# A change to a kernel

A Trainium2 kernel in raw Bass. Each change is traced through the code before it is run; then its result is given, and at the end why.

## The inputs

From the reference program:

~~~python
D_MODEL = 2048
BATCH = 1
SEQ = 256
DEPTH = 1
DEC_BATCH = 8
DEC_SEQ = 4
PAST_LEN = 2048
PAGE_SIZE = 128
MIX_WIDTH = D_MODEL
GLA_WIDTH = MIX_WIDTH // 2
GLA_HEADS = 4
GLA_DV = GLA_WIDTH // GLA_HEADS
GLA_DK = GLA_DV // 2
GLA_GATE_RANK = 16
GLA_TAU = 16.0
GLA_CHUNK = 16
MOBA_WIDTH = MIX_WIDTH - GLA_WIDTH
MOBA_HEADS = 8
MOBA_DH = MOBA_WIDTH // MOBA_HEADS
MOBA_BLOCK = 256
MOBA_TOPK = 3
MOBA_QBLOCK = 16
PEER_HEADS = 8
PEER_NKEYS = 128
PEER_EXPERTS = PEER_NKEYS * PEER_NKEYS
PEER_TOPK = 16
PEER_QDIM = 128
PEER_TOKEN_BLOCK = 128
PLE_DIM = 256
RMS_EPS = 1e-6
IN_WIDTHS = (GLA_HEADS * GLA_DK, GLA_HEADS * GLA_DK, GLA_WIDTH, GLA_WIDTH, GLA_GATE_RANK,
             MOBA_WIDTH, MOBA_WIDTH, MOBA_WIDTH)
IN_TOTAL = sum(IN_WIDTHS)
kernel_name = 'hymba_gla_moba_peer_decode_step'
_drawn_inputs = setup_inputs
def setup_inputs(seed: int = 0) -> dict:
    key = jax.random.key(seed)
    ks = jax.random.split(key, 24)
    n_pages = PAST_LEN // PAGE_SIZE
    n_used = DEC_BATCH * n_pages
    n_phys = n_used + (n_used + 3) // 4
    D = D_MODEL
    gla_k = GLA_HEADS * GLA_DK
    def nrm(k, shape, s=1.0):
        return s * jax.random.normal(k, shape, jnp.float32)
    return {
        'x_prompt': nrm(ks[0], (BATCH, SEQ, D)),
        'x_sample': nrm(ks[1], (DEC_BATCH, DEC_SEQ, D)),
        'cache_k': nrm(ks[2], (DEPTH, n_phys, PAGE_SIZE, MOBA_HEADS, MOBA_DH)),
        'cache_v': nrm(ks[3], (DEPTH, n_phys, PAGE_SIZE, MOBA_HEADS, MOBA_DH)),
        'state_gla': nrm(ks[4], (DEPTH, DEC_BATCH, GLA_HEADS, GLA_DK, GLA_DV)),
        'page_table': jax.random.permutation(ks[5], n_phys)[:n_used].reshape(DEC_BATCH, n_pages).astype(jnp.int32),
        'p_prompt': nrm(ks[6], (DEPTH, BATCH, SEQ, PLE_DIM)),
        'p_sample': nrm(ks[7], (DEPTH, DEC_BATCH, DEC_SEQ, PLE_DIM)),
        'g_mix': 1.0 + nrm(ks[8], (DEPTH, D), 0.1),
        'w_in': nrm(ks[9], (DEPTH, D, IN_TOTAL), D ** -0.5),
        'w_gate_up': nrm(ks[10], (DEPTH, GLA_GATE_RANK, gla_k), GLA_GATE_RANK ** -0.5),
        'b_gate': nrm(ks[11], (DEPTH, gla_k), 0.1),
        'g_gla_out': 1.0 + nrm(ks[12], (DEPTH, GLA_DV), 0.1),
        'w_out': nrm(ks[13], (DEPTH, MIX_WIDTH, D), MIX_WIDTH ** -0.5),
        'g_ffn': 1.0 + nrm(ks[14], (DEPTH, D), 0.1),
        'w_peer_q': nrm(ks[15], (DEPTH, D, PEER_HEADS * PEER_QDIM), D ** -0.5),
        'peer_sub_keys': nrm(ks[16], (DEPTH, PEER_HEADS, 2, PEER_NKEYS, PEER_QDIM // 2), (PEER_QDIM // 2) ** -0.5),
        'peer_u': nrm(ks[17], (DEPTH, PEER_EXPERTS, D), D ** -0.5),
        'peer_v': nrm(ks[18], (DEPTH, PEER_EXPERTS, D), PEER_HEADS ** -0.5),
        'w_ple_gate': nrm(ks[19], (DEPTH, D, D), D ** -0.5),
        'w_ple_proj': nrm(ks[20], (DEPTH, PLE_DIM, D), PLE_DIM ** -0.5),
        'g_final': 1.0 + nrm(ks[21], (D,), 0.1),
    }
def setup_inputs(seed=0):
    import zlib
    import numpy as np
    out = dict(_drawn_inputs(seed))
    spreads = {}
    factors = {}
    for name, (base, spread) in spreads.items():
        noise = np.random.default_rng([zlib.crc32(name.encode()), seed]).standard_normal(out[name].shape)
        drawn = base * np.exp(spread * noise) if base else spread * noise
        out[name] = __import__('jax').numpy.asarray(drawn.astype(out[name].dtype))
    for name, factor in factors.items():
        out[name] = (out[name] * factor).astype(out[name].dtype)
    return out
~~~

## The kernel

This version passes the check below. Parts that the changes do not touch are left out, as marked.

~~~python
from contextlib import ExitStack
import numpy as np
import concourse.bass as bass
from concourse import mybir
F32 = mybir.dt.float32
I32 = mybir.dt.int32
U32 = mybir.dt.uint32
ALU = mybir.AluOpType
ACT = mybir.ActivationFunctionType
AX = mybir.AxisListType
P = 128
D = 2048
KT = D // P
T = 256
DB, TQ = 8, 4
TS = DB * TQ
N = T + TS
# ... lines 18 to 20 left out
GH, GDK, GDV = 4, 128, 256
MH, DH = 8, 128
RANK = 16
PH, PK, PKEYS = 8, 16, 128
# ... lines 25 to 29 left out
LOW = -3e38
SCALE = float(DH) ** -0.5
QG, KG, RG, VG, QM, KM, VM = 0, 4, 8, 16, 24, 32, 40
# ... lines 33 to 39 stand in the diff
WS = WT + KT * RANK
UNITS = 8
# ... lines 42 to 49 left out
LEVELS = (1, 2, 3, 4, 5, 6, 7)
NCONST = 11
ZW = 32
class Link:
    def __init__(self, eng, sem):
        self.eng, self.sem, self.n, self.turn, self.per = eng, sem, 0, None, 0
# ... lines 56 to 62 left out
        self.turn, self.per, self.first = turn, per, self.n
# ... lines 64 to 66 left out
        self.turn = None
def program(nc, A, O):
    ctx = ExitStack()
    with ctx:
        def sb(name, shape, dt=F32):
            return ctx.enter_context(nc.sbuf_tensor(name, shape, dt))
        def sem(name):
            return ctx.enter_context(nc.semaphore(name))
        xT = sb("xT", [P, KT, N])
        aT = sb("aT", [P, KT, N])
        wring = sb("wring", [P, SLOTS, WS])
        big = sb("big", [P, 28160])
        ident = sb("ident", [P, P])
# ... lines 80 to 92 left out
        qe = sb("qe", [P, GH, TS])
        tokb = sb("tokb", [TS, DB])
        fold = sb("fold", [P, TS])
        proj = big[:, 0:NIN * N].rearrange("p (j n) -> p j n", n=N)
        vnat = big[:, NIN * N:NIN * N + 3 * D].rearrange("p (t c) -> p t c", c=D)
        kept = ([vnat[:, t, i * 512:(i + 1) * 512] for t in range(3) for i in range(2)] +
                [subk[:, :, :].rearrange("p h k -> p (h k)")[:, i * 512:(i + 1) * 512] for i in range(2)])
        flatx = xT[:, :, :].rearrange("p k n -> p (k n)")
# ... lines 101 to 115 stand in the diff
        vmflat = big[:, VM * N:VM * N + 2 * 1024]
        vpage = ([kflat[:, r * 1024:(r + 1) * 1024] for r in range(8)] + [vmflat[:, r * 1024:(r + 1) * 1024] for r in range(2)] +
                 [states[:, r, :] for r in (1, 2)])
        gstate = [kflat[:, i * 1024:(i + 1) * 1024] for i in range(2)]
        vb = [kflat[0:TS, (2 + i) * 1024:(3 + i) * 1024] for i in range(2)]
        kend = kflat[:, 4096:4096 + 3 * 512].rearrange("p (t c) -> p t c", c=512)
        kendT = kflat[:, 5632:5632 + GH * N].rearrange("p (h n) -> p h n", n=N)
# ... lines 123 to 216 left out
        wgu = st[:, 512:1024]
        ps = ctx.enter_context(nc.psum_tensor("ps", [P, 8, 512], F32))
        epsc = small[:, 20:21]
        def sems(text):
            return [sem(n) for n in text.split()]
        subk_in = sem("subk_in")
# ... lines 223 to 229 stand in the diff
        ones_set, eps_set, gmix_in, raw_set = sems("ones_set eps_set gmix_in raw_set")
        squares, sum_sq, roots, normed, y_ready = sems("squares sum_sq roots normed y_ready")
        sq_added, emb_mm, emb_out = sems("sq_added emb_mm emb_out")
        z_done, z_out, gate_mm, gate_out, loga_ln = sems("z_done z_out gate_mm gate_out loga_ln")
        vt_done, vt_out = sems("vt_done vt_out")
        exps_in, exps_out = sems("exps_in exps_out")
        lev_in, lev_mm, lev_out = sems("lev_in lev_mm lev_out")
        kend_in, kexp_out, kend_t, kend_out = sems("kend_in kexp_out kend_t kend_out")
        og_mm, og_out, gs_mm, gs_out = sems("og_mm og_out gs_mm gs_out")
        state_in = [sem(f"state_in{i}") for i in range(2)]
        state_out, states_gone, vb_done, state_mm, state_new = sems("state_out states_gone vb_done state_mm state_new")
        og_sq, og_ssum, og_rt, silu_done, og_done = sems("og_sq og_ssum og_rt silu_done og_done")
        pb_done, pq_mm, pq_s, pe_done, pp_done, pt_mm, pt_out, po_mm, po_out = sems(
            "pb_done pq_mm pq_s pe_done pp_done pt_mm pt_out po_mm po_out")
        k_in = [sem(f"k_in{i}") for i in range(4)]
        v_in = [sem(f"v_in{i}") for i in range(3)]
        k_free, v_free = sems("k_free v_free")
        kept_in, own_mm = sems("kept_in own_mm")
        qp_done, sc_out, sx_done, rden_done, pT_mm, pT_out, pv_done, so_out, sot_mm, sot_out, onat_out, onat_mm = sems(
            "qp_done sc_out sx_done rden_done pT_mm pT_out pv_done so_out sot_mm sot_out onat_out onat_mm")
        bsum_mm, sel_in, sel_mm, max_in, max_mm, top_in, top_mm, den_mm = sems(
            "bsum_mm sel_in sel_mm max_in max_mm top_in top_mm den_mm")
        query_mm, query_out, score_mm, score_out, cn_mm, cn_out = sems("query_mm query_out score_mm score_out cn_mm cn_out")
        u_in = [sem(f"u_in{k}") for k in range(UR)]
        vt_in = [sem(f"vt_in{k}") for k in range(VR)]
        top_done, exp_done, late_idx, u_read, gelu_done, coef_done = sems("top_done exp_done late_idx u_read gelu_done coef_done")
        diag_set, pe_units, yn_out, yt_mm, yt_out = sems("diag_set pe_units yn_out yt_mm yt_out")
        sig_done, gate_done, el_done, sqr_done, ssq_mm, tile_mm = sems("sig_done gate_done el_done sqr_done ssq_mm tile_mm")
        pass_in = [sem(f"pass_in{k}") for k in range(3)]
# ... lines 259 to 266 stand in the diff
        HS_OUT, HST_MM, HST_OUT, GATES_MM, GATES_OUT, HS_NEW, HS_SQ, SS_MM, SS_OUT, YS_READY = range(1, 11)
# ... lines 268 to 275 stand in the diff
        turns = NU // UNITS
        heads = 2 * PH
# ... lines 278 to 286 left out
        def _(sp):
# ... lines 288 to 292 left out
            sp.dma_start(gmix[:, :], A["g_mix"]).then_inc(gmix_in, 16)
            for k in range(SLOTS):
                sp.dma_start(wring[:, k, 0:WT], A["w_in"][k + NIN - NMO, :, :]).then_inc(w_in[k], 16)
            for dst, src in consts:
                sp.dma_start(dst, src).then_inc(const_in, 16)
            def weights(turn, width, src, first):
                for k in range(SLOTS):
                    sp.wait_ge(w_slots_free, (turn + first) * SLOTS + k + 1)
                    sp.dma_start(wring[:, k, 0:width], src[bass.ds(turn * SLOTS + k, 1), :, :]
                                 .rearrange("a p w -> p (a w)")).then_inc(w_in[k], 16)
            def k_pages(group, ring):
                for pg in range(4):
                    page = sp.value_load(pages[0:1, bass.ds(group * 4 + pg, 1)], min_val=0, max_val=n_pages - 1)
                    sp.dma_start(kpage[ring * 4 + pg],
                                 A["kT"][bass.ds(page, 1), :, :].rearrange("a p c -> p (a c)")).then_inc(k_in[ring], 16)
            def v_pages(group):
# ... lines 309 to 313 left out
                    sp.wait_ge(v_free, group - 2)
                for pg in range(4):
# ... lines 316 to 325 stand in the diff
                             .rearrange("a p w -> p (a w)")).then_inc(w_in[k], 16)
            moba_weights(1, 0)
# ... lines 328 to 340 left out
            for dst, src in ((sbias, "sbias"), (sown, "sown"), (rows, "rows"), (torows, "torows"), (alike, "alike"), (spread, "spread")):
                sp.dma_start(dst, A[src]).then_inc(attn_in, 16)
            with sp.Fori(2, NMO // SLOTS - 1) as i:
                for k in range(SLOTS):
                    for c in range(2):
                        if c:
                            moba_weights(i + 1, k)
                        sp.wait_ge(k_free, i * 8 + (2 * k + c - 15))
# ... lines 349 to 387 stand in the diff
            with sp.Fori(1, NOUT // SLOTS) as i:
                weights(i, WT, A["w_out"], W_OUT)
            for h in range(NPQ):
                if h < 2:
                    sp.wait_ge(w_slots_free, NMO + NOUT + h + 1)
                else:
                    sp.wait_ge(query_mm, h - 1)
                sp.dma_start(wring[:, h % 2, 0:WT], A["w_pq"][h, :, :]).then_inc(w_in[h % 2], 16)
# ... lines 396 to 398 left out
            sp.dma_start(pleT, A["pleT"]).then_inc(ple_in, 16)
            sp.wait_ge(top_done, tops.index(heads + PH - 1) + 1)
            for k in range(2):
                sp.dma_start(pnat[k], A["w_pp"][:, k, :]).then_inc(ple_in, 16)
            sp.dma_start(gfins, A["g_fins"]).then_inc(ple_in, 16)
            sp.dma_start(alike2, A["alike"]).then_inc(ple_in, 16)
# ... lines 405 to 481 left out
        def _(act):
# ... lines 483 to 493 left out
            def value_out(m):
# ... lines 495 to 497 left out
                act.activation(vnat[0:n, t, (2 * (m < 6) + q) * 512:(2 * (m < 6) + q + 1) * 512], ps[0:n, vbank[m], :], ACT.Copy).then_inc(vt_out, 1)
# ... lines 499 to 505 left out
            act.activation(zT, ps[:, 6, 0:N], ACT.Copy).then_inc(z_out, 1)
# ... lines 507 to 511 left out
            act.wait_ge(gate_out, GH)
            own(act.activation(ek, eq, ACT.Abs))
            own(act.activation(ek, ek, ACT.Exp, scale=-1.0))
            act.activation(ek, ek, ACT.Ln, bias=1.0).then_inc(loga_ln, 1)
            act.wait_ge(banks_free, 2 * SLOTS)
            with act.Fori(1, NMO // SLOTS) as i:
# ... lines 518 to 527 stand in the diff
                act.activation(sownp, sownp, ACT.Exp, bias=small[0:TS, 16:17], accum_out=small[0:TS, 19:20]).then_inc(sx_done, 1)
            def probabilities_out(b):
                act.wait_ge(pT_mm, b + 1)
# ... lines 531 to 544 stand in the diff
            act.activation(ebend[:, :, :], cumb[:, :, T + TQ - 1:N:TQ], ACT.Exp).then_inc(kexp_out, 1)
            def decays(m):
                n = N if m < 2 else T
                act.wait_ge(exps_in, m + 1)
                act.activation(eq[:, :, 0:n], dist_e[:, :, 0:n], ACT.Relu, scale=-1.0)
                own(act.activation(ek[:, :, 0:n], dist_e[:, :, 0:n], ACT.Relu))
                act.activation(eq[:, :, 0:n], eq[:, :, 0:n], ACT.Exp, scale=-1.0)
                act.activation(ek[:, :, 0:n], ek[:, :, 0:n], ACT.Exp, scale=-1.0).then_inc(exps_out, 1)
            def prompt_exps(h):
                s = h % 2
                if h >= 2:
                    act.wait_ge(pq_s, h - 1)
                act.activation(pbias[s], pdist, ACT.Copy, scale=2.0 ** (-8.0 * (h + 1) / MH)).then_inc(pb_done, 1)
                act.wait_ge(pq_s, h + 1)
                for q, (lo, n) in enumerate(((0, P), (P, 2 * P))):
                    act.activation(pprob[s][:, lo:lo + n], pprob[s][:, lo:lo + n], ACT.Exp, bias=small[:, 4 * s + q:4 * s + q + 1],
                                   accum_out=small[:, 8 + 4 * s + q:9 + 4 * s + q]).then_inc(pe_done, 1)
            def prompt_copies(h):
                act.wait_ge(pt_mm, h + 1)
# ... lines 564 to 570 stand in the diff
                    for t, (lo, n) in enumerate(TT):
                        act.wait_ge(kend_t, t + 1)
                        act.activation(kend[0:n, t, :], ps[0:n, 4 + t, :], ACT.Copy).then_inc(kend_out, 1)
# ... lines 574 to 580 stand in the diff
            for h in range(GH):
                act.wait_ge(og_ssum, h + 1)
                act.activation(ek[:, h, :], ps[:, 6 + h % 2, 0:N], ACT.Sqrt, bias=epsc, scale=1.0 / GDV).then_inc(og_rt, 1)
            root(2)
            act.wait_ge(gs_mm, 1)
            own(act.activation(gsp[:, 0:512], ps[:, 4, :], ACT.Copy))
            act.activation(gsp[:, 512:1024], ps[:, 5, :], ACT.Copy).then_inc(gs_out, 1)
            def query_copied(h):
                act.wait_ge(query_mm, h + 1)
                act.activation(qpT[:, h, :], ps[:, h % 2, 0:N], ACT.Copy).then_inc(query_out, 1)
            def scores_copied(h):
                act.wait_ge(score_mm, h + 1)
                for hf in range(2):
                    act.activation(scores01[:, h, :, hf, :], ps[:, 2 + 2 * (h % 2) + hf, 0:2 * P].rearrange("p (t k) -> p t k", k=P),
                                   ACT.Copy).then_inc(score_out, 1)
            def turned(t):
                for q in range(4):
                    act.wait_ge(cn_mm, 4 * t + q + 1)
                    act.activation(cnat[:, t, q * 512:(q + 1) * 512], ps[:, 4 + q, :], ACT.Copy).then_inc(cn_out, 1)
# ... lines 600 to 687 left out
            act.activation(hs, ps[:, 0, :], ACT.Copy).then_inc(sample_step, 1)
            act.wait_ge(sample_step, HST_MM)
            act.activation(hsT, ps[:, 1, :], ACT.Copy).then_inc(sample_step, 1)
# ... lines 691 to 694 left out
            act.wait_ge(sample_step, SS_MM)
            act.activation(ssum, ps[:, 1, 0:1], ACT.Sqrt, bias=epsc, scale=1.0 / D).then_inc(sample_step, 1)
# ... lines 697 to 703 stand in the diff
                pe.matmul(ps[:, 7, 0:N], ones[:, :], rstd[:, :], start=True, stop=True).then_inc(sum_sq, 1)
            def tiles(i, first, rhs, normed_first=None):
                for k in range(SLOTS):
                    pe.wait_ge(w_in[k], (i + first + 1) * 16)
# ... lines 708 to 713 left out
                    mm.then_inc(w_slots_free, 1)
            for k in range(SLOTS):
# ... lines 716 to 718 left out
                pe.wait_ge(w_in[k], 16)
# ... lines 720 to 726 left out
            for kt in range(KT):
                c = kt % 4
                mm = pe.matmul(ps[c * ZW:(c + 1) * ZW, 6, 0:N], wz[:, kt, :], aT[:, kt, :], start=(kt < 4), stop=(kt >= KT - 4),
                               tile_position=(0, c * ZW), skip_group_check=True)
# ... lines 731 to 760 left out
            def turn_value(m):
                t, q = (m % 6) // 2, m % 2
                lo, n = TT[t]
                if m >= 4:
                    pe.wait_ge(vt_out, m - 3)
                for f in range(4):
                    mm = pe.transpose(ps[0:n, vbank[m], f * P:(f + 1) * P], proj[:, (VM if m < 6 else VG) + 4 * q + f, lo:lo + n], ident[:, :])
                mm.then_inc(vt_done, 1)
# ... lines 769 to 772 left out
            def own_scores(b):
                pe.wait_ge(qp_done, DB + b + 1)
                if b:
                    pe.wait_ge(pT_out, 2 * b)
                for h in range(MH):
                    mm = pe.matmul(ps[0:TS, 5, 2 * TS:3 * TS], qpad[:, h * TS:(h + 1) * TS], proj[:, KM + h, T:N], start=(h == 0), stop=(h == MH - 1))
                mm.then_inc(own_mm, 1)
            def block_sums(b):
                pe.wait_ge(kept_in, b + 3)
                if b:
                    pe.wait_ge(rden_done, b)
                for a in range(2):
                    mm = pe.matmul(ps[0:TS, 2, a:NBLK:2], rowpair[a], psums[:, b * NG:(b + 1) * NG], start=True, stop=True)
                mm.then_inc(bsum_mm, 1)
            def masks_back(b):
                pe.wait_ge(sel_in, b + 1)
                for a in range(2):
                    mm = pe.matmul(ps[:, 2, 0:NG], torows[:, a * P:(a + 1) * P], s8[:, 40 + a:48:2], start=(a == 0), stop=(a == 1))
                mm.then_inc(sel_mm, 1)
            def row_maxima(b):
                pe.wait_ge(max_in, b + 1)
                for j in range(4):
                    mm = pe.matmul(ps[0:TS, 2, j:j + 1], rowof[j], psum8[:, 4:5], start=True, stop=True)
                mm.then_inc(max_mm, 1)
            def maximum_back(b):
                pe.wait_ge(top_in, b + 1)
                pe.matmul(ps[:, 2, 0:1], torows[:, 2 * P:3 * P], s8[:, 48:49], start=True, stop=True).then_inc(top_mm, 1)
            def turn(b):
                pe.wait_ge(sx_done, 2 * b + 2)
                then_plain(pe)
                for g in range(NG):
                    pe.transpose(ps[:, 4, g * P:(g + 1) * P], kept[b][:, g * PAGE:(g + 1) * PAGE], ident[:, :])
# ... lines 805 to 817 stand in the diff
            def values(b, g):
                if g == 0:
                    pe.wait_ge(pT_out, 2 * b + 2)
                    if b:
                        pe.wait_ge(so_out, 2 * b)
                pe.wait_ge(v_in[(4 * b + g) % 3], ((4 * b + g) // 3 + 1) * 64)
                for c in range(2):
                    for j in range(4):
                        mm = pe.matmul(ps[j * TS:(j + 1) * TS, 6 + c, :], sprobT[:, g * P + j * TS:g * P + (j + 1) * TS],
                                       vpage[4 * ((4 * b + g) % 3) + j][:, c * 512:(c + 1) * 512], start=(g == 0), stop=(g == NG - 1 and j != 2 + c),
                                       tile_position=(0, j * TS))
                mm.then_inc(v_free, 1)
                if g == NG - 1:
                    for c in range(2):
                        j = 2 + c
                        mm = pe.matmul(ps[j * TS:(j + 1) * TS, 6 + c, :], sownT, vnat[0:TS, 2, 1024 + c * 512:1024 + (c + 1) * 512],
                                       start=False, stop=True, tile_position=(0, j * TS))
                    mm.then_inc(pv_done, 1)
            def own_heads(b):
                pe.wait_ge(so_out, 2 * b + 2)
                for c in range(2):
# ... lines 839 to 881 stand in the diff
                               start=True, stop=True)
            mm.then_inc(onat_mm, 1)
            pe.wait_ge(sot_out, 1)
            def level(m):
                pe.wait_ge(lev_in, m + 1)
                q_, k_ = (qs, ks) if m else (proj[:, QG:QG + 4, :], proj[:, KG:KG + 4, :])
# ... lines 888 to 895 left out
                if m <= 2:
                    for h in range(GH):
                        mm = pe.matmul(ps[0:TS, 2, h * TS:(h + 1) * TS], k_[:, h, T:N], q_[:, h, T:N], start=True, stop=True)
                mm.then_inc(lev_mm, 1)
            def request_state(b):
                pe.wait_ge(state_in[b % 2], (b // 2 + 1) * 16)
# ... lines 902 to 910 stand in the diff
                mm.then_inc(state_mm, 1)
            def prompt_scores(h):
                if h:
                    pe.wait_ge(pq_s, h)
                pe.matmul(ps[:, 6, 0:P], proj[:, QM + h, 0:P], proj[:, KM + h, 0:P], start=True, stop=True)
                pe.matmul(ps[:, 6, P:3 * P], proj[:, QM + h, P:T], proj[:, KM + h, 0:T], start=True, stop=True).then_inc(pq_mm, 1)
            def prompt_values(h):
# ... lines 918 to 923 left out
                mm.then_inc(pt_mm, 1)
# ... lines 925 to 932 left out
            for t, (lo, n) in enumerate(TT):
                for h in range(GH):
                    mm = pe.transpose(ps[0:n, 4 + t, h * P:(h + 1) * P], kendT[:, h, lo:lo + n], ident[:, :])
# ... lines 936 to 947 stand in the diff
                h, c = j // 2, j % 2
                if j >= 2:
                    pe.wait_ge(og_out, j - 1)
                bank = 4 + j % 2
                v0, v1, v2 = (vnat[0:n, t, h * GDV + c * P:h * GDV + (c + 1) * P] for t, (_, n) in enumerate(TT))
                pe.matmul(ps[:, bank, T:N], v2, gatt_s[:, h * TS:(h + 1) * TS], start=True, stop=True)
                pe.matmul(ps[:, bank, 0:P], v0, gatt[:, h * P:(h + 1) * P], start=True, stop=True)
                pe.matmul(ps[:, bank, P:T], v0, gatt_top[:, h * P:(h + 1) * P], start=True, stop=False)
                pe.matmul(ps[:, bank, P:T], v1, gatt[:, 512 + h * P:512 + (h + 1) * P], start=False, stop=True).then_inc(og_mm, 1)
            pe.wait_ge(po_out, MH)
# ... lines 958 to 1046 left out
            def embedding(m):
# ... lines 1048 to 1052 left out
                bank = 1 + m % 3
# ... lines 1054 to 1137 left out
        def _(dve):
# ... lines 1139 to 1169 left out
            for lo in (0, P):
                for h in range(GH):
                    ins = dve.tensor_tensor_scan(cumb[:, h, lo:lo + P], ones[:, :], dist_e[:, h, lo:lo + P],
# ... lines 1173 to 1186 left out
            def keep_scores(b):
                dve.wait_ge(k_free, (b + 1) * NG)
                bank = ps[:, 4 + b % 2, :]
# ... lines 1190 to 1246 left out
            dve.tensor_copy(proj[:, OT + 8:OT + 16, T:N], ps[:, 2, 0:MH * TS].rearrange("p (h t) -> p h t", t=TS)).then_inc(sot_out, 1)
            for h in range(GH):
                dve.tensor_scalar(kendT[:, h, 0:T], cumb[:, h, 0:T], -1.0, cumb[:, h, T - 1:T], ALU.mult, ALU.add)
# ... lines 1250 to 1256 stand in the diff
                B = 2 << m
                n = N if m < 2 else T
                blocks = lambda a: a.rearrange("p (c x) -> p c x", x=B)
                for h in range(GH):
                    src = blocks(cumb[:, h, 0:n])
                    ins = dve.tensor_tensor(blocks(dist_e[:, h, 0:n]), src, src[:, :, B // 2 - 1:B // 2].broadcast_to([P, n // B, B]), ALU.subtract)
                ins.then_inc(exps_in, 1)
            def decayed(m):
# ... lines 1265 to 1267 left out
                dve.tensor_tensor(ks[:, :, 0:n], proj[:, KG:KG + 4, 0:n], ek[:, :, 0:n], ALU.mult).then_inc(lev_in, 1)
                dve.wait_ge(lev_in, m + 2)
            def add_level(m):
                dve.wait_ge(lev_mm, m + 1)
                if m == len(LEVELS) + 1:
                    dve.tensor_copy(gatt_top, ps[:, 0, :]).then_inc(lev_out, 1)
# ... lines 1274 to 1279 left out
                for c, n, w, to, tmp in parts:
                    mk = mask[0:n, 0:w].rearrange("p (o t) -> p o t", o=1).broadcast_to([n, GH, w])
                    ins = dve.tensor_tensor(v(tmp if m else to, w), v(ps[0:n, c, 0:GH * w], w), mk, ALU.mult)
                own(ins)
                if m:
                    for c, n, w, to, tmp in parts:
                        ins = dve.tensor_tensor(to, to, tmp, ALU.add)
# ... lines 1287 to 1296 stand in the diff
                                                   in1=ps[:, 4 + h // 2, (h % 2) * GDV:(h % 2 + 1) * GDV], op0=ALU.mult, op1=ALU.add)
                ins.then_inc(state_new, 1)
            def prompt_scores(h):
# ... lines 1300 to 1302 left out
                if h >= 2:
                    dve.wait_ge(pt_mm, h - 1)
                own(dve.scalar_tensor_tensor(out=pprob[s], in0=ps[:, 6, 0:384], scalar=SCALE, in1=pbias[s], op0=ALU.mult, op1=ALU.add))
                dve.tensor_reduce(small[:, 4 * s:4 * s + 1], pprob[s][:, 0:P], AX.X, ALU.max, negate=True)
                dve.tensor_reduce(small[:, 4 * s + 1:4 * s + 2], pprob[s][:, P:3 * P], AX.X, ALU.max, negate=True).then_inc(pq_s, 1)
            def prompt_probabilities(h):
                s = h % 2
                dve.wait_ge(pe_done, 2 * h + 2)
                own(dve.reciprocal(small[:, 8 + 4 * s:10 + 4 * s], small[:, 8 + 4 * s:10 + 4 * s]))
                dve.tensor_scalar(pprob[s][:, 0:P], pprob[s][:, 0:P], small[:, 8 + 4 * s:9 + 4 * s], None, ALU.mult)
# ... lines 1313 to 1319 stand in the diff
                own_values(m)
                if m:
# ... lines 1322 to 1325 left out
                add_level(m)
                decayed(m)
# ... lines 1328 to 1335 stand in the diff
                if j == 0:
                    dve.wait_ge(state_new, DB)
                dve.tensor_copy(o_[:, 0:T], b_[:, 0:T])
                dve.tensor_tensor(o_[:, T:N], o_[:, T:N], b_[:, T:N], ALU.add).then_inc(og_out, 1)
            dve.wait_ge(silu_done, 1)
            for h in range(GH):
                dve.wait_ge(og_rt, h + 1)
                own(dve.reciprocal(ek[:, h, :], ek[:, h, :]))
                for j in (2 * h, 2 * h + 1):
                    ins = dve.scalar_tensor_tensor(out=proj[:, OT + j, :], in0=proj[:, OT + j, :], scalar=ggla[:, j % 2:j % 2 + 1],
                                                   in1=ek[:, h, :], op0=ALU.mult, op1=ALU.mult)
                own(ins)
                for j in (2 * h, 2 * h + 1):
                    dve.tensor_tensor(proj[:, OT + j, :], proj[:, OT + j, :], proj[:, RG + j, :], ALU.mult).then_inc(og_done, 1)
            for j in range(16):
                ins = dve.memset(iota16[:, j:j + 1], float(j))
# ... lines 1352 to 1365 left out
            def top16(lists, values, index):
                for r in range(2):
                    at = slice(8 * r, 8 * r + 8)
                    for l, x in enumerate(lists):
                        ins = dve.max(values[l][:, at], x)
                    own(ins)
                    then_plain(dve)
                    for l, x in enumerate(lists):
                        ins = dve.max_index(index[l][:, at], values[l][:, at], x)
                    own(ins)
                    then_plain(dve)
                    if r == 0:
                        for l, x in enumerate(lists):
                            ins = dve.match_replace(x, values[l][:, at], x, LOW)
# ... lines 1380 to 1387 left out
            def top_pairs(head):
# ... lines 1389 to 1399 left out
                for s in range(2):
                    ins = dve.tensor_tensor(onehot[:, s], iota16.rearrange("p (o i) -> p o i", o=1).broadcast_to([P, 16, 16]),
                                            posf[:, s].rearrange("p (k o) -> p k o", o=1).broadcast_to([P, 16, 16]), ALU.is_equal)
                own(ins)
                for s in range(2):
                    ins = dve.tensor_tensor(onehot[:, s], onehot[:, s], halff[:, s].rearrange("p (o i) -> p o i", o=1).broadcast_to([P, 16, 16]), ALU.mult)
# ... lines 1406 to 1425 left out
            def quarters(x):
                for g in range(1, 4):
                    part = slice(TS * g, TS * g + TS)
                    ins = dve.tensor_copy(x[part, 2 * P:2 * P + TS], x[part, 2 * P + TS * g:2 * P + TS * g + TS])
                return ins
            def add_back(t):
                lo, n = TT[t]
                dve.wait_ge(yt_mm, t + 1)
                for q in range(4):
                    x_ = xT[:, 4 * q:4 * q + 4, lo:lo + n]
                    ins = dve.tensor_tensor(x_, x_, ps[:, 4 * (t % 2) + q, :].rearrange("p (k n) -> p k n", n=P)[:, :, 0:n], ALU.add)
# ... lines 1437 to 1441 left out
            for i in range(heads):
                j0 = i * PK
                more, rest = i + 1 < heads, 1 <= i <= PH
# ... lines 1445 to 1525 left out
def _weight_tiles(w):
    r, c = w.shape
    return w.reshape(r // P, P, c // P, P).transpose(2, 1, 0, 3).reshape(c // P, P, -1)
def _features(x):
    return x.T.reshape(-1, P, x.shape[0]).transpose(1, 0, 2)
def _constants():
# ... lines 1532 to 1542 left out
    tok = np.arange(TS)
    own = [np.where((tok // TQ == b) & (tok % TQ <= row_q), row_slope * (tok % TQ - row_q), NEG) for b in range(DB)]
    f = lambda a: np.ascontiguousarray(a, dtype=np.float32)
    return {
        "ident": f(np.eye(P)),
        "masks": f(np.stack(masks, 1)),
        "pdist": f(np.concatenate([dist[0][:, 0:P], dist[1]], 1)),
        "sbias": f(past),
        "sown": f(np.stack(own, 1)),
        "rows": f(np.concatenate(pair + page, 1)),
        "torows": f(np.concatenate([pair[0].T, pair[1].T, of_query.T], 1)),
# ... lines 1554 to 1559 stand in the diff
    import concourse.bacc as bacc
    from concourse.bass_utils import run_bass_kernel_spmd
    x = {k: np.asarray(v) for k, v in inputs.items()}
    w_in = x["w_in"][0]
    c = np.cumsum([0, 512, 512, 1024, 1024, RANK, 1024, 1024, 1024])
    col = lambda i: w_in[:, c[i]:c[i + 1]]
    gain = lambda g: g.reshape(-1, P).T
    tokens = np.concatenate([x["x_prompt"].reshape(T, D), x["x_sample"].reshape(TS, D)])
    ple = np.concatenate([x["p_prompt"].reshape(T, PLE), x["p_sample"].reshape(TS, PLE)])
# ... lines 1569 to 1575 stand in the diff
        "g_mix": gain(x["g_mix"][0]),
        "g_ffn": gain(x["g_ffn"][0]),
        "g_fin": gain(x["g_final"]),
        "g_gla": gain(x["g_gla_out"][0]),
        "w_out": _weight_tiles(x["w_out"][0]),
        "w_pq": _weight_tiles(x["w_peer_q"][0]),
# ... lines 1582 to 1597 left out
    A = {k[3:]: nc.dram_tensor(k, v.shape, mybir.dt.from_np(v.dtype), kind="ExternalInput").ap() for k, v in arrays.items()}
# ... lines 1599 to 1609 left out
~~~

## The check

Each version is built for the chip and then run in the instruction-level simulator with its race detector on. The run must end, and the outputs must be finite and agree with the reference within bounds. A version can fail by a data race, a semaphore race, a deadlock, NaN or inf, wrong values, a read of memory that it has not written, or a refusal by the build. The simulator fills memory that was never written with NaN and refuses most reads of bytes that still belong to an earlier tile.

## Change 1, to the kernel above

~~~diff
--- before.py
+++ after.py
@@ -33,7 +33,8 @@
 OT = VG
 NIN = 48
 NMO = 24
-GT3 = (NIN - NMO) // DB
+NGL = NIN - NMO
+LATE_TILES = 6
 NOUT, NPQ, NPLE = 16, 8, 16
 SLOTS = 4
 WT = KT * P
@@ -101,15 +102,20 @@
         flata = aT[:, :, :].rearrange("p k n -> p (k n)")
         chunk = [r[:, i * GH * N:(i + 1) * GH * N].rearrange("p (h n) -> p h n", n=N)
                  for r in (flatx, flata) for i in range(4)]
-        cumb, dist_e, eq, ek, qs, ks = chunk[0:6]
+        cumb, dist_e, eq, ek = chunk[0:4]
+        late23 = wring[:, 2:SLOTS, :].rearrange("p s w -> p (s w)")
+        qs, ks = (late23[:, i * GH * N:(i + 1) * GH * N].rearrange("p (h n) -> p h n", n=N) for i in range(2))
         osq = flatx[:, 0:8 * N].rearrange("p (j n) -> p j n", n=N)
         st = states[:, :, :].rearrange("p s c -> p (s c)")
         gatt, gatt_s, gatt_top = st[:, 0:1024], st[0:TS, 1024:1152], st[:, 1152:1664]
         gtmp, gtmp_s = st[:, 1664:2688], st[0:TS, 2688:2816]
         gsp = st[:, 1024:2048]
-        pdist = flata[:, 2304:2688]
-        pbias = [flata[:, 2688 + i * 384:3072 + i * 384] for i in range(2)]
-        pprob = [flata[:, 3456 + i * 384:3840 + i * 384] for i in range(2)]
+        pdist = late23[:, 2304:2688]
+        pbias = [late23[:, 2688 + i * 384:3072 + i * 384] for i in range(2)]
+        pprob = [late23[:, 3456 + i * 384:3840 + i * 384] for i in range(2)]
+        ofrequest = late23[:, 4224:4224 + DB * TS]
+        qeb = [st[:, 2816 + i * P:2816 + (i + 1) * P] for i in range(2)]
+        snat = st[:, 2816:3072]
         kflat = big[:, NIN * N + 3 * D:NIN * N + 3 * D + 8 * 1024]
         kpage = ([big[:, r * 1024:(r + 1) * 1024] for r in range(6)] + [states[:, r, :] for r in (1, 2)] +
                  [kflat[:, r * 1024:(r + 1) * 1024] for r in range(8)])
@@ -223,7 +229,8 @@
         const_in, x_again, late_in, ple_in = sems("const_in x_again late_in ple_in")
         x_in = [sem(f"x_in{q}") for q in range(4)]
         sums_done, attn_in, gproj_free, gbank_free = sems("sums_done attn_in gproj_free gbank_free")
-        gproj_in = [sem(f"gproj_in{j}") for j in range(GT3)]
+        gproj_in = [sem(f"gproj_in{j}") for j in range(2)]
+        snat_out, snat_mm = sems("snat_out snat_mm")
         w_in = [sem(f"w_in{k}") for k in range(SLOTS)]
         w_slots_free = sem("w_slots_free")
         banks_free = sem("banks_free")
@@ -259,8 +266,8 @@
         wple_in = ([(pass_in[p % 3], 16 * (p // 3 + 1)) for p in range(8)] +
                    [(w_in[k], (NMO + NOUT) // SLOTS * 16 + (64 if k < 2 else 0) + 16) for k in range(SLOTS)] +
                    [(x_in[k], 32) for k in range(4)])
-        again_in = [sem(f"again_in{k}") for k in range(2)] + gproj_in
-        again_at = [16, 16] + [DB * 16 + 16] * GT3
+        again_in = [sem(f"again_in{k}") for k in range(3)] + gproj_in
+        again_at = [16] * 3 + [NGL // 2 * 16 + 16] * 2
         sq_summed = sem("sq_summed")
         sample_step = sem("sample_step")
         dve_own, act_own, stored, kv_stored, waits_over = sems("dve_own act_own stored kv_stored waits_over")
@@ -268,8 +275,9 @@
         block = ctx.enter_context(nc.Block())
         TT = [(0, P), (P, P), (T, TS)]
         NG = NPG // 4
-        vbank = (0, 1, 2, 3, 0, 1, 0, 3, 4, 5, 0, 3)
-        gbank = (3, 0)
+        vbank = (0, 1, 2, 3, 0, 1, 4, 5, 3, 0, 4, 5)
+        gbank = [(3, 0)[n % 2] for n in range(NGL - LATE_TILES)] + [2] * LATE_TILES
+        place = [n if n < 8 else VG + n - 8 if n < 16 else RG + n - 16 for n in range(NGL)]
         W_OUT, W_PQ = NMO // SLOTS, (NMO + NOUT) // SLOTS
         n_pages = A["kT"].shape[0]
         tile_of = lambda j: min(j // P, 2)
@@ -316,10 +324,12 @@
                     page = sp.value_load(pages[0:1, group * 4 + pg:group * 4 + pg + 1], min_val=0, max_val=n_pages - 1)
                     sp.dma_start(vpage[(group % 3) * 4 + pg],
                                  A["v"][bass.ds(page, 1), :, :].rearrange("a p c -> p (a c)")).then_inc(v_in[group % 3], 16)
-            def gla_weights(b, j):
-                sp.wait_ge(gproj_free, b * GT3 + j + 1)
-                sp.dma_start(wring[:, j, 0:WT], A["w_in"][bass.ds(b * GT3 + j, 1), :, :]
-                             .rearrange("a p w -> p (a w)")).then_inc(gproj_in[j], 16)
+            def gla_weights(n):
+                if n < 2:
+                    sp.wait_ge(w_slots_free, NMO + n + 1)
+                else:
+                    sp.wait_ge(gproj_free, n - 1)
+                sp.dma_start(wring[:, n % 2, 0:WT], A["w_in"][n, :, :]).then_inc(gproj_in[n % 2], 16)
             def moba_weights(i, k):
                 sp.wait_ge(w_slots_free, i * SLOTS + k + 1)
                 sp.dma_start(wring[:, k, 0:WT], A["w_in"][bass.ds(i * SLOTS + k + NIN - NMO, 1), :, :]
@@ -349,39 +359,45 @@
                         k_pages(i * 8 + (2 * k + c - 12), (2 * k + c) % 4)
             for k in range(SLOTS):
                 for c in range(2):
-                    if c and k < GT3:
-                        sp.wait_ge(w_slots_free, NMO + k + 1)
-                        gla_weights(0, k)
+                    if c and k < 2:
+                        gla_weights(k)
                     if k < 2:
                         sp.wait_ge(k_free, 24 + 2 * k + c + 1)
                         k_pages(28 + 2 * k + c, (2 * k + c) % 4)
             v_pages(0)
             v_pages(1)
             v_pages(2)
-            for j in range(GT3):
-                gla_weights(1, j)
+            gla_weights(2)
+            gla_weights(3)
+            sp.wait_ge(w_slots_free, NMO + SLOTS)
+            sp.dma_start(pdist, A["pdist"]).then_inc(late_in, 16)
+            sp.dma_start(ofrequest, A["ofrequest"]).then_inc(late_in, 16)
             sp.wait_ge(vt_out, 6)
             for t, (lo, n) in enumerate(TT):
                 sp.dma_start(O["v_new"][lo:lo + n, :], vnat[0:n, t, 1024:2048]).then_inc(kv_stored, 16)
             sp.dma_start(O["k_new"], proj[:, KM:KM + MH, :]).then_inc(kv_stored, 16)
             for b in range(DB):
                 v_pages(4 * b + 3)
-                if b + 2 < DB:
-                    gla_weights(b + 2, 0)
+                gla_weights(2 * b + 4)
                 if b + 1 < DB:
                     v_pages(4 * b + 4)
                     v_pages(4 * b + 5)
-                if b + 2 < DB:
-                    gla_weights(b + 2, 1)
+                gla_weights(2 * b + 5)
                 if b + 1 < DB:
                     v_pages(4 * b + 6)
-                if b + 2 < DB:
-                    gla_weights(b + 2, 2)
-            sp.wait_ge(gproj_free, NIN - NMO + GT3)
-            sp.dma_start(pdist, A["pdist"]).then_inc(late_in, 16)
             sp.wait_ge(pT_mm, DB)
             sp.dma_start(subk[:, :, :], A["subk"]).then_inc(subk_in, 16)
-            weights(0, WT, A["w_out"], W_OUT)
+            for n in range(NGL - LATE_TILES + 2, NGL):
+                gla_weights(n)
+            for k in range(SLOTS):
+                if k < 2:
+                    sp.wait_ge(gproj_free, NGL - 1 + k)
+                if k == 2:
+                    sp.wait_ge(lev_mm, len(LEVELS) + 2)
+                    sp.wait_ge(pt_mm, MH)
+                    sp.wait_ge(pq_s, MH)
+                    sp.wait_ge(vb_done, DB)
+                sp.dma_start(wring[:, k, 0:WT], A["w_out"][k, :, :]).then_inc(w_in[k], 16)
             sp.wait_ge(kv_stored, 16 * 4)
             sp.wait_ge(og_done, 8)
             sp.dma_start(xT[:, :, :], A["xT"]).then_inc(x_again, 16)
@@ -518,10 +534,9 @@
                 copy_out(i, 0, proj[:, NIN - NMO:NIN, :])
             for m in range(6):
                 value_out(m)
-            def gla_out(b, j):
-                act.wait_ge(gproj_free, b * GT3 + j + 1 + GT3)
-                act.activation(proj[:, bass.ds(b * GT3 + j, 1), :].rearrange("p a n -> p (a n)"), ps[:, gbank[(b * GT3 + j) % 2], 0:N],
-                               ACT.Copy).then_inc(gbank_free, 1)
+            def gla_out(n):
+                act.wait_ge(gproj_free, n + 1)
+                act.activation(proj[:, place[n], :], ps[:, gbank[n], 0:N], ACT.Copy).then_inc(gbank_free, 1)
             def probabilities(b):
                 act.wait_ge(sc_out, b + 1)
                 act.activation(kept[b], kept[b], ACT.Exp, bias=small[:, 16:17], accum_out=small[:, 17:18]).then_inc(sx_done, 1)
@@ -531,14 +546,14 @@
                 act.activation(sprobT, ps[:, 4, :], ACT.Copy).then_inc(pT_out, 1)
                 act.activation(sownT, ps[0:TS, 5, 0:TS], ACT.Copy).then_inc(pT_out, 1)
             for b in range(DB):
-                gla_out(b, 0)
-                gla_out(b, 1)
+                gla_out(2 * b)
+                gla_out(2 * b + 1)
                 probabilities(b)
                 probabilities_out(b)
-                gla_out(b, 2)
+            gla_out(2 * DB)
+            gla_out(2 * DB + 1)
             for m in range(6, 12):
                 value_out(m)
-            act.activation(proj[:, RG:RG + 8, :], proj[:, RG:RG + 8, :], ACT.Silu).then_inc(silu_done, 1)
             act.wait_ge(kend_in, 1)
             act.activation(kendT, kendT, ACT.Exp).then_inc(kexp_out, 1)
             act.activation(qe[:, :, :], cumb[:, :, T:N], ACT.Exp).then_inc(kexp_out, 1)
@@ -564,7 +579,7 @@
                 act.activation(pprobT[h % 2], ps[:, 7, 0:384], ACT.Copy).then_inc(pt_out, 1)
                 act.wait_ge(po_mm, h + 1)
                 act.activation(proj[:, OT + 8 + h, 0:T], ps[:, 7, 0:T], ACT.Copy).then_inc(po_out, 1)
-            act.wait_ge(late_in, 16)
+            act.wait_ge(late_in, 32)
             for m in range(len(LEVELS) + 1):
                 decays(m)
                 if m == 0:
@@ -574,7 +589,11 @@
                 prompt_exps(m)
                 if m:
                     prompt_copies(m - 1)
+                if m >= MH - LATE_TILES:
+                    gla_out(2 * MH + m)
             prompt_copies(MH - 1)
+            act.wait_ge(gbank_free, 2 + NGL)
+            act.activation(proj[:, RG:RG + 8, :], proj[:, RG:RG + 8, :], ACT.Silu).then_inc(silu_done, 1)
             for h in range(GH):
                 act.wait_ge(og_out, 2 * h + 2)
                 act.activation(osq[:, 2 * h:2 * h + 2, :], proj[:, OT + 2 * h:OT + 2 * h + 2, :], ACT.Square).then_inc(og_sq, 1)
@@ -697,7 +716,7 @@
         @block.tensor
         def _(pe):
             for s_, n in ((w_slots_free, SLOTS), (banks_free, SLOTS), (kept_in, 2),
-                          (gproj_free, GT3), (gbank_free, 2)):
+                          (gbank_free, 2)):
                 pe.sem_inc(s_, n)
             def sum_squares(n):
                 pe.wait_ge(sq_added, n)
@@ -805,13 +824,15 @@
                 pe.transpose(ps[0:TS, 5, 0:TS], sownp, ident[0:TS, 0:TS]).then_inc(pT_mm, 1)
                 pe.matmul(ps[:, 2, 0:1], alike, small[:, 17:18], start=True, stop=False)
                 pe.matmul(ps[:, 2, 0:1], torows[:, 2 * P:3 * P], small[0:TS, 19:20], start=False, stop=True).then_inc(den_mm, 1)
-            def gla_tile(b, j, second):
+            def gla_tile(n, second):
                 if not second:
-                    pe.wait_ge(gproj_in[j], (b + 1) * 16)
-                    pe.wait_ge(gbank_free, b * GT3 + j + 1)
-                bank = gbank[(b * GT3 + j) % 2]
+                    pe.wait_ge(gproj_in[n % 2], (n // 2 + 1) * 16)
+                    if n < NGL - LATE_TILES:
+                        pe.wait_ge(gbank_free, n + 1)
+                    else:
+                        pe.wait_ge(gbank_free, n + 2)
                 for kt in range(KT // 2 * second, KT // 2 * (1 + second)):
-                    mm = pe.matmul(ps[:, bank, 0:N], wring[:, j, kt * P:(kt + 1) * P], aT[:, kt, :],
+                    mm = pe.matmul(ps[:, gbank[n], 0:N], wring[:, n % 2, kt * P:(kt + 1) * P], aT[:, kt, :],
                                    start=(kt == 0), stop=(kt == KT - 1))
                 if second:
                     mm.then_inc(gproj_free, 1)
@@ -839,43 +860,41 @@
                     mm = pe.matmul(ps[c * TS:(c + 1) * TS, 1, :], spread[:, 28 - b * TQ:60 - b * TQ], so[:, c * 512:(c + 1) * 512],
                                    start=(b == 0), stop=(b == DB - 1), tile_position=(0, c * TS), skip_group_check=True)
                 mm.then_inc(sot_mm, 1)
-            for b in range(-1, DB - 1):
+            for b in range(-1, DB):
                 nxt = b + 1
-                gla_tile(nxt, 0, 0)
-                own_scores(nxt)
-                block_sums(nxt)
+                more = nxt < DB
+                gla_tile(2 * nxt, 0)
+                if more:
+                    own_scores(nxt)
+                    block_sums(nxt)
+                if b >= 1:
+                    own_heads(b - 1)
                 if b >= 0:
                     values(b, 0)
-                gla_tile(nxt, 0, 1)
-                masks_back(nxt)
+                gla_tile(2 * nxt, 1)
+                if more:
+                    masks_back(nxt)
                 if b >= 0:
                     values(b, 1)
-                gla_tile(nxt, 1, 0)
-                row_maxima(nxt)
+                gla_tile(2 * nxt + 1, 0)
+                if more:
+                    row_maxima(nxt)
                 if b >= 0:
                     values(b, 2)
-                gla_tile(nxt, 1, 1)
-                maximum_back(nxt)
+                gla_tile(2 * nxt + 1, 1)
+                if more:
+                    maximum_back(nxt)
                 if b >= 0:
                     values(b, 3)
-                gla_tile(nxt, 2, 0)
-                turn(nxt)
-                if b >= 0:
-                    own_heads(b)
-                gla_tile(nxt, 2, 1)
-            values(DB - 1, 0)
-            values(DB - 1, 1)
-            pe.wait_ge(gbank_free, 2 + NIN - NMO)
+                if more:
+                    turn(nxt)
+            pe.wait_ge(gbank_free, 2 + NGL - LATE_TILES)
             pe.wait_ge(pT_out, 2 * DB)
-            turn_value(6)
-            turn_value(7)
-            values(DB - 1, 2)
-            turn_value(8)
-            turn_value(9)
-            values(DB - 1, 3)
+            for m in range(6, 10):
+                turn_value(m)
+            own_heads(DB - 1)
             turn_value(10)
             turn_value(11)
-            own_heads(DB - 1)
             pe.wait_ge(onat_out, 1)
             for h in range(MH):
                 mm = pe.matmul(ps[:, 2, h * TS:(h + 1) * TS], onat[:, (h % 4) * DH:(h % 4 + 1) * DH], ident[0:2 * TS, (h // 4) * TS:(h // 4 + 1) * TS],
@@ -902,9 +921,9 @@
                 pe.wait_ge(vb_done, b + 1)
                 if b:
                     pe.wait_ge(state_new, b)
-                for j in range(8):
-                    pe.matmul(ps[:, 3, j * TQ:(j + 1) * TQ], gstate[b % 2][:, (j // 2) * GDV + (j % 2) * P:(j // 2) * GDV + (j % 2 + 1) * P],
-                              qe[:, j // 2, b * TQ:(b + 1) * TQ], start=True, stop=True)
+                for h in range(GH):
+                    pe.matmul(ps[h * TS:(h + 1) * TS, 3, 0:GDV], qeb[b % 2][:, h * TS:(h + 1) * TS], gstate[b % 2][:, h * GDV:(h + 1) * GDV],
+                              start=(b == 0), stop=(b == DB - 1), tile_position=(0, h * TS), skip_group_check=True)
                 for h in range(GH):
                     mm = pe.matmul(ps[:, 4 + h // 2, (h % 2) * GDV:(h % 2 + 1) * GDV], kend[0:TS, 2, h * P:(h + 1) * P],
                                    vb[b % 2][:, h * GDV:(h + 1) * GDV], start=True, stop=True)
@@ -936,12 +955,21 @@
                 mm.then_inc(kend_t, 1)
             pe.wait_ge(kend_out, 3)
             for m in range(len(LEVELS) + 1):
+                tile = 2 * MH + m if m >= MH - LATE_TILES else None
                 prompt_scores(m)
+                if tile:
+                    gla_tile(tile, 0)
                 request_state(m)
                 if m:
                     prompt_values(m - 1)
+                if tile:
+                    gla_tile(tile, 1)
                 level(m + 1)
             prompt_values(MH - 1)
+            pe.wait_ge(snat_out, 1)
+            for c in range(2):
+                mm = pe.transpose(ps[:, 3, 256 + c * P:256 + (c + 1) * P], snat[:, c * P:(c + 1) * P], ident[:, :])
+            mm.then_inc(snat_mm, 1)
             pe.wait_ge(state_new, DB)
             pe.wait_ge(lev_out, len(LEVELS) + 2)
             for j in range(8):
@@ -1250,7 +1278,7 @@
                 b_ = cumb[:, h, T:N].rearrange("p (b x) -> p b x", x=TQ)
                 ins = dve.tensor_tensor(kendT[:, h, T:N].rearrange("p (b x) -> p b x", x=TQ), b_[:, :, TQ - 1:TQ].broadcast_to([P, DB, TQ]), b_, ALU.subtract)
             ins.then_inc(kend_in, 1)
-            dve.wait_ge(gbank_free, 2 + NIN - NMO)
+            dve.wait_ge(gbank_free, 2 + NGL - LATE_TILES)
             dve.tensor_scalar(proj[:, QG:QG + 4, :], proj[:, QG:QG + 4, :], float(GDK) ** -0.5, None, ALU.mult).then_inc(lev_in, 1)
             dve.wait_ge(lev_in, 1)
             def distances(m):
@@ -1287,10 +1315,12 @@
                     own(ins)
                 dve.sem_inc(lev_out, 1)
             def own_values(b):
-                dve.tensor_scalar(vb[b % 2], vnat[0:TS, 2, 0:1024], tokb[:, b:b + 1], None, ALU.mult).then_inc(vb_done, 1)
+                dve.tensor_scalar(vb[b % 2], vnat[0:TS, 2, 0:1024], tokb[:, b:b + 1], None, ALU.mult)
+                dve.tensor_tensor(qeb[b % 2].rearrange("p (h t) -> p h t", t=TS), qe[:, :, :],
+                                  ofrequest[:, b * TS:(b + 1) * TS].rearrange("p (o t) -> p o t", o=1).broadcast_to([P, GH, TS]),
+                                  ALU.mult).then_inc(vb_done, 1)
             def request_state(b):
                 dve.wait_ge(state_mm, b + 1)
-                dve.tensor_copy(proj[:, OT:OT + 8, T + b * TQ:T + (b + 1) * TQ], ps[:, 3, 0:8 * TQ].rearrange("p (j t) -> p j t", t=TQ))
                 for h in range(GH):
                     s_ = gstate[b % 2][:, h * GDV:(h + 1) * GDV]
                     ins = dve.scalar_tensor_tensor(out=s_, in0=s_, scalar=ebend[:, h, b:b + 1],
@@ -1313,7 +1343,8 @@
                 dve.tensor_scalar(pprob[s][:, P:3 * P], pprob[s][:, P:3 * P], small[:, 9 + 4 * s:10 + 4 * s], None, ALU.mult).then_inc(pp_done, 1)
             distances(0)
             dve.wait_ge(kexp_out, 3)
-            dve.tensor_tensor(qe[:, :, :], qe[:, :, :], proj[:, QG:QG + 4, T:N], ALU.mult)
+            dve.wait_ge(late_in, 32)
+            own(dve.tensor_tensor(qe[:, :, :], qe[:, :, :], proj[:, QG:QG + 4, T:N], ALU.mult))
             dve.tensor_tensor(kendT, kendT, proj[:, KG:KG + 4, :], ALU.mult).then_inc(kend_in, 1)
             dve.wait_ge(vt_out, 12)
             for m in range(len(LEVELS) + 1):
@@ -1328,8 +1359,13 @@
                 if m < len(LEVELS):
                     distances(m + 1)
             request_state(DB - 1)
+            dve.tensor_copy(snat, ps[:, 3, 0:GDV]).then_inc(snat_out, 1)
             prompt_probabilities(MH - 1)
             add_level(len(LEVELS) + 1)
+            dve.wait_ge(snat_mm, 1)
+            for c in range(2):
+                ins = dve.tensor_copy(proj[:, OT + c:OT + 8:2, T:N], ps[:, 3, 256 + c * P:256 + (c + 1) * P].rearrange("p (h t) -> p h t", t=TS))
+            own(ins)
             for j in range(8):
                 o_, b_ = proj[:, OT + j, :], ps[:, 4 + j % 2, 0:N]
                 dve.wait_ge(og_mm, j + 1)
@@ -1554,6 +1590,7 @@
         "alike": f(row % TS == row.T % TS),
         "tokb": f(tok[:, None] // TQ == np.arange(DB)),
         "spread": f(np.concatenate([np.arange(60) == 28 + row % TQ, row % TS // TQ == np.arange(MH)], 1)),
+        "ofrequest": f(np.tile((tok[None, :] // TQ == np.arange(DB)[:, None]).reshape(1, -1), (P, 1))),
         "fold": f(np.arange(P)[:, None] % TS == tok),
     }
 def kernel(**inputs):
@@ -1569,7 +1606,7 @@
     arrays = {
         "xT": _features(tokens),
         "pleT": _features(ple),
-        "w_in": _weight_tiles(np.concatenate([col(0), col(1), col(3), col(2), col(5), col(6), col(7)], 1)),
+        "w_in": _weight_tiles(np.concatenate([col(0), col(1), col(2), col(3), col(5), col(6), col(7)], 1)),
         "w_z": np.pad(col(4).reshape(KT, P, RANK).transpose(1, 0, 2), ((0, 0), (0, 0), (0, ZW - RANK))),
         "w_gu": np.tile(np.pad(x["w_gate_up"][0], ((0, ZW - RANK), (0, 0))), (4, 1)),
         "b_gate": gain(x["b_gate"][0]),
~~~

### Trace

1. The hunks, in the diff's order:
- Constants: `GT3` becomes `NGL = 24` and `LATE_TILES = 6`.
- Views: `qs`, `ks`, `pdist`, `pbias`, `pprob` move from `aT` to `late23` (wring slots 2 and 3). New: `ofrequest` there, `qeb` and `snat` in `st`.
- Semaphores: `gproj_in` has 2 entries; `snat_out`, `snat_mm` are new; `again_in` and `again_at` follow.
- Tables: `vbank` 6..11, `gbank` (3, 0 alternating for n<18, then bank 2), `place`.
- SP: `gla_weights(n)` on slots 0 and 1, an early `pdist` and `ofrequest`, a guarded first w_out load.
- ACT: `gla_out(n)`, late copies in the level loop, Silu moved later.
- PE: `gla_tile(n)`, 18 tiles in the request loop, 6 in the level loop; `own_heads` shifted; new sample-state matmuls and the `snat` transposes.
- DVE: `qeb`, `snat`, final copies, waits.
- Host: `ofrequest`, column order of `w_in`.

2. Space in `late23`. WS = 2048 + 16·16 = 2304, so two slots hold 4608 columns. `qs`, `ks` end at 2·4·288 = 2304, `pdist` at 2688, `pbias` at 3456, `pprob` at 4224, `ofrequest` at 4224 + 256 = 4480. It fits. `qeb` and `snat` are st 2816..3072, after `gtmp_s`, which ends at 2816. The writes to `late23` follow `sp.wait_ge(w_slots_free, NMO + SLOTS)`, value 28: four initial plus 24 finished tiles. ACT and DVE both wait `late_in` 32, the sum of both DMAs. Closed.

3. Do column order and `place` agree? Tiles 0..7 are q and k. Tiles 8..15 are now col(2), the values, placed at VG 16..23. Tiles 16..23 are col(3), placed at RG 8..15. They agree.

4. Can weight loads and tiles block each other? `gla_weights(2)` needs `gproj_free` ≥ 1, met by tile 0. In SP trip b=0, `v_pages(3)` needs `v_free` 1 and `gla_weights(4)` needs `gproj_free` 3, that is tile 2. PE at nxt=1 issues values(0,0) and then the second half of tile 2, whose weights were loaded before the loop. `v_pages(4)`, `v_pages(5)` need values(0,1) and values(0,2), which precede the second half of tile 3; `gla_weights(5)` needs that tile. Trip b=7 loads tiles 18 and 19 after tiles 16 and 17. Tiles 20..23 need `gproj_free` 19..22. No cycle shows. Each `gproj_in[j]` receives 12·16 = 192, so `again_at` = 208 is right.

5. `own_heads(b-1)` waits `so_out` ≥ 2b, the same value that values(b,0) already waits. It still precedes values(b,0), so `so` is read before the next product. Nothing new there.

6. Turned values: banks 4, 5, 3, 0, 4, 5. Before them PE waits `gbank_free` 20 (tiles 0..17 copied) and `pT_out` 16 (banks 4 and 5 copied). `turn_value(10)` waits `vt_out` ≥ 7, the copy of m=6, and m=11 waits 8. These reuses are ordered.

7. Sample state. `request_state(b)` writes four 32-partition quadrants of bank 3, `start=(b == 0)`. The Trainium skill's PSUM page says `first_mm` clears bank × written quadrants, so the four groups are independent. Masking q by request makes the other requests' rows zero, so accumulation over b gives every row once. `snat` holds rows (h, t); the transposes give dv by (h, t), and `proj[:, OT + c:OT + 8:2, T:N]` takes j = 2h + c. The handshake is `snat_out`, then `snat_mm`. Consistent.

8. Bank 2 in the level loop. Late tiles write `ps[:, gbank[n], 0:N]` with gbank = 2, first at m = MH − 6 = 2, tile 18. Who else uses bank 2 there? In `level`: `if m <= 2:` writes `ps[0:TS, 2, h * TS:(h + 1) * TS]`. So level(2), issued at the end of PE trip m=1, leaves sample scores in bank 2, columns 0..127. DVE takes them in `add_level(2)` after `dve.wait_ge(lev_mm, m + 1)`, through `ps[0:n, c, 0:GH * w]`. The definition of `parts` is left out. The sample width survives in `n = N if m < 2 else T`, which feeds level(1) and level(2), and a four-token request needs blocks of 2 and of 4; so level(2)'s sample scores are consumed.

9. Does any wait put tile 18 after that read? PE trip 1 ends with level(2). Trip 2 runs `prompt_scores(2)`, waiting `pq_s` ≥ 2, then `gla_tile(18, 0)`. That tile waits `gproj_in[0]` ≥ 160 and `gbank_free` ≥ 20. The value 20 was reached before the turned values, since PE itself waited for it. The weights of tile 18 were requested at SP trip b=7. Neither wait concerns `lev_out`.

10. What does `pq_s` ≥ 2 imply? It is DVE's prompt_scores(1). The call sits in left-out lines 1322 to 1325, before `add_level(m)`; with the printed helpers and the trailing `prompt_probabilities(MH - 1)`, trip 1 is its place. That precedes add_level(1), and so add_level(2). The visible waits on DVE's work after it in `request_state(2)`, `vb_done` ≥ 3 and `state_new` ≥ 2, come after the first half of the tile and are themselves earlier than add_level(2) on DVE. Any `lev_out` wait hidden in level(3) comes later still.

11. So the first eight matmuls of tile 18 start on bank 2, all 128 partitions, columns 0..287, right after level(2), while DVE still has prompt scores and probabilities to do before `add_level(2)` reads partitions 0..31 of that bank. DVE's prompt_scores(2) needs `pq_mm` from the matmul just before the tile, so the read normally comes after the overwrite. The PSUM page also makes a TensorE write beside a VectorE read of one bank × quadrant a collision. Left unordered, this is a race, and wrong values in `gatt_s` would follow.

12. Tiles 19..23 each wait `gbank_free` ≥ n + 2, which orders them against ACT's copies. Level(3) onward does not touch bank 2.

13. The w_out load into slots 2 and 3 waits `lev_mm` 9, `pt_mm` 8, `pq_s` 8 and `vb_done` 8, covering `qs`, `ks`, `pprob` and `ofrequest`. Silu waits `gbank_free` 26, all 24 tiles. Both close.

14. Weighing. The only fault met is bank 2 at m = 2: PE's tile 18 against DVE's read of level(2). It depends on no unlucky timing, since no printed wait separates the two. The race detector is expected to report it before the outputs are compared; wrong values are the second possibility.

Verdict before the run: it fails with a data race (chance of passing: 8 in 100).

### Result

The version failed with a data race.

~~~text
PsumBankConflict: PSUM bank conflict (core 0): DVE READ(ps) and the earlier PE WRITE(ps) both use PSUM bank 2, partitions 0-31, and nothing orders them: the earlier instruction is PE instruction #2337 and engine DVE is only synchronized with PE instructions through #2329.
Prior Instruction I-9461 :  PE Matmult out=[dt.float32@ps_set+1024:[[4096, 128], [1, 288]]] in=[dt.float32@aT_set+2016:[[4608, 128], [1, 288]], dt.float32@wring_set+896:[[9216, 128], [1, 128]]] start_tensor_calc=False stop_tensor_calc=False tile_size=(128, 128) tile_position=(0, 0) 
Current Instruction I-13397 : DVE TensorTensor out=[dt.float32@states_set+2688:[[3072, 32], [1, 128]]] in=[dt.float32@ps_set+1024:[[4096, 32], [1, 128]], dt.float32@masks_set+128:[[896, 32], [0, 4], [1, 32]]] op=AluOpType.mult  update:S[dve_own]++1
~~~

## Trying a fix

Steps 8 to 11 found this. PE #2337 is tile 18's eighth matmul: offsets 896 = 7·128 and 2016 = 7·288. I-13397 is `add_level(2)` filling `gtmp_s`. The repair must hold late tiles until that read ends: `lev_out` 3, counting levels 0 to 2.

~~~diff
--- before.py
+++ after.py
@@ -832,4 +832,5 @@
                     else:
                         pe.wait_ge(gbank_free, n + 2)
+                        pe.wait_ge(lev_out, 3)
                 for kt in range(KT // 2 * second, KT // 2 * (1 + second)):
                     mm = pe.matmul(ps[:, gbank[n], 0:N], wring[:, n % 2, kt * P:(kt + 1) * P], aT[:, kt, :],
~~~

`add_level` raises `lev_out` after its reads, so count 3 puts tile 18 behind the last sample read of bank 2. Deadlock is the new risk: DVE needs `level(2)`, `state_mm` 2 and `prompt_scores(2)`, all issued by PE before the wait, and ACT needs only earlier values. DVE's left-out call order is inferred. A fault later in the kernel, never reached by the first run, remains possible. Chance of passing: 83 in 100.

The patched version passed the check.

The run confirms that `lev_out` 3 closes the conflict and that nothing later fails in the simulator; the patched version was not run on a chip. It cures the fault. PE gives up starting tile 18, and what follows it in trip 2, before DVE ends `add_level(2)`. Tiles 19 to 23 find the count already met. DVE's call order was inferred, since part of it stands in left-out lines.

## Why change 1 failed

The deciding rule comes from the message: two engines' accesses to one PSUM bank and quadrant must be ordered. The PSUM page agrees: such accesses can collide on the chip with wrong data, and here the scores would be overwritten as well (not run). Before the change no GLA tile wrote bank 2, since `gbank` was banks 3 and 0 and all GLA tiles were issued before the level loop.

The trace in hindsight. Steps 8 to 11 decided it, and they hold.

Step 8 left the definition of `parts` open; the message's 32-partition read of bank 2 into `gtmp_s` settles it. Step 10 placed DVE's `prompt_scores` in left-out lines, and the gap of eight PE instructions supports that placing. Step 12's claim that later levels avoid bank 2 rests partly on the left-out lines of `level`; the patched version's pass showed no conflict there in the simulator.

To carry over. When a change gives matmul tiles another PSUM bank or another place in the order, list the other users of that bank. For each read or write by another engine in a quadrant that the tile writes, find the wait that puts it and the tile's writes in the order that the data needs.
